# A change to a kernel

A Trainium2 kernel in raw Bass. Each change is traced through the code before it is run; then its result is given, and at the end why.

## The inputs

From the reference program:

~~~python
D_MODEL = 2048
BATCH = 1
SEQ = 256
DEPTH = 1
POOL_WINDOWS = (2, 4, 8, 16)
POOL_GROUPS = 4
POOL_GROUP_DIM = D_MODEL // 16
POOL_WIDTH = POOL_GROUPS * POOL_GROUP_DIM
GDN_HEAD_DIM = 128
GDN_HEADS = (3 * D_MODEL // 8) // GDN_HEAD_DIM
GDN_WIDTH = GDN_HEADS * GDN_HEAD_DIM
GDN_CONV = 4
GDN_CHUNK = 64
LRU_BLOCK_DIM = 128
LRU_WIDTH = D_MODEL - POOL_WIDTH - GDN_WIDTH
LRU_BLOCKS = LRU_WIDTH // LRU_BLOCK_DIM
LRU_CONV = 4
LRU_C = 8.0
IN_SIZES = (POOL_WIDTH, GDN_WIDTH, GDN_WIDTH, GDN_WIDTH, GDN_WIDTH, GDN_HEADS, GDN_HEADS, LRU_WIDTH, LRU_WIDTH)
IN_COLS = POOL_WIDTH + 4 * GDN_WIDTH + 2 * GDN_HEADS + 2 * LRU_WIDTH
D_FF = 3 * D_MODEL
FFN_CONV = 3
EPS = 1e-6
DEPTH_2 = 2
CHUNK = 64
Q_BLOCK = 128
N_BRANCH = 3
BRANCH_WIDTH = D_MODEL // 2
A_NOPE = 128
A_ROPE = 64
A_V = 128
A_HEADS = BRANCH_WIDTH // A_V
A_Q_RANK = D_MODEL // 4
A_KV_RANK = D_MODEL // 8
A_ROPE_THETA = 10000.0
B_DK = 64
B_DV = 128
B_HEADS = BRANCH_WIDTH // B_DV
B_ROT = B_DK // 4
def setup_inputs(seed=0):
    out = dict(first_inputs(seed))
    for name, value in second_inputs(seed + 1).items():
        if name != "x":
            out[name + "_2"] = value
    return out
def setup_inputs(seed=0):
    import zlib
    import numpy as np
    out = dict(_drawn_inputs(seed))
    spreads = {}
    factors = {'norm1_w': 3.225,
     'pool_b': 8.0,
     'gdn_norm_w': 5.776,
     'lru_conv_b': 2.809,
     'lru_ba': 8.0,
     'lru_bx': 8.0,
     'norm2_w': 3.378,
     'g_pre_2': 4.1,
     'a_g_cq_2': 8.0,
     'a_g_ckv_2': 8.0,
     'a_g_q_2': 8.0,
     'a_g_k_2': 8.0,
     'b_g_q_2': 8.0,
     'b_g_k_2': 8.0,
     'b_g_sub_2': 8.0,
     'c_g_q_2': 8.0,
     'c_g_k_2': 8.0,
     'c_rel_bias_2': 4.687}
    for name, (base, spread) in spreads.items():
        noise = np.random.default_rng([zlib.crc32(name.encode()), seed]).standard_normal(out[name].shape)
        drawn = base * np.exp(spread * noise) if base else spread * noise
        out[name] = jnp.asarray(drawn.astype(out[name].dtype))
    for name, factor in factors.items():
        out[name] = (out[name] * factor).astype(out[name].dtype)
    return out
~~~

## The kernel

This version passes the check below. Parts that the changes do not touch are left out, as marked.

~~~python
from contextlib import ExitStack
import concourse.bass as bass
import numpy as np
from concourse import mybir
F32 = mybir.dt.float32
F32R = mybir.dt.float32r
ALU = mybir.AluOpType
ACT = mybir.ActivationFunctionType
LN_EXP = "natural_log_exp_and_others"
GELU_TANH = "gelu_apprx_tanh_and_others"
SIGMOID = "sigmoid_and_others"
P = 128
# ... lines 13 to 17 left out
UNIT = KT * P
NEG = -1e30
POOL_WINDOWS = (2, 4, 8, 16)
GH = 6
# ... lines 22 to 28 left out
AB_COLS = (KT - 1) * 2 * GH + P
NL = 2
NH = 8
B_GDN, B_POOL, B_LRU, B_WOUT, B_FFN = 0, 6, 7, 10, 14
# ... lines 33 to 36 left out
for _name, _n in (("norm1", KT), ("norm2", KT), ("final", KT), ("gdn_conv", GH * 3 * 4), ("gdn_norm", 1),
                  ("lru_conv", LB * 4), ("lru_cb", LB), ("lru_ba", LB), ("lru_bx", LB), ("lru_lam", LB),
                  ("pool_b", 4), ("pool_scale", 4), ("ffn_conv", FT * 3), ("dt_bias", 2 * GH), ("a_log", 2 * GH), ("pre0", KT)):
# ... lines 40 to 72 left out
def shared_constants():
    t = np.arange(P)
    return np.concatenate([np.eye(P, dtype=np.float32), np.ones((P, P), np.float32),
# ... lines 76 to 80 left out
def build_program(nc, t, out):
    with ExitStack() as ctx:
        S = Semaphores(nc)
# ... lines 84 to 86 left out
        def at_least(eng, name, value):
            if isinstance(value, int) and value <= 0:
                return
            eng.wait_ge(S[name], value)
# ... lines 91 to 98 left out
        ident, ones, ones64 = shared[:, 0:P], shared[:, P:2 * P], shared[:, 2 * P:3 * P]
# ... lines 100 to 103 left out
        bank = [ctx.enter_context(nc.psum_tensor(f"bank{i}", [P, 512], F32)) for i in range(2)]
# ... lines 105 to 118 left out
        def split_hi_part(act, n, b, k, cols=UNIT):
            at_least(act, f"raw_full{b}", 16 * n + 16)
            at_least(act, "unit_done", 4 * n + b - 1)
            c = parts(cols)[k]
            act.activation(w_hi[:, b % 2, c], raw[:, b, c], ACT.Copy).then_inc(S["hi_done"], 1)
        def split_lo_part(dve, n, b, k, cols=UNIT):
            c = parts(cols)[k]
            dve.wait_ge(S["hi_done"], 8 * n + 2 * b + k + 1)
            dve.tensor_tensor(w_lo[:, b % 2, c], raw[:, b, c], w_hi[:, b % 2, c].bitcast(F32),
                              ALU.subtract).then_inc(S["lo_done"], 1)
        def split_lo(dve, n, b, cols=UNIT):
            for k in range(2):
                split_lo_part(dve, n, b, k, cols)
# ... lines 132 to 192 left out
        def sum_squares(pe, j, width=SEQ):
            pe.wait_ge(S["tile_acc"], (KT - 1) * (j + 1))
            pe.matmul(m[0][:, 0:width], ones, tn[:, 0, 0:width], start=True, stop=False)
# ... lines 196 to 198 left out
            pe.matmul(m[0][:, 0:width], ones, sqx[:, 1, 0:width], start=False, stop=True).then_inc(S["sum_mm"], 1)
# ... lines 200 to 209 left out
def first_block(nc, t, ctx, S, g):
    sb, at_least, first_tiles = g["sb"], g["at_least"], g["first_tiles"]
    load_unit, split_hi, split_hi_part, split_lo, split_lo_part, unit, unit_tiles, of = (
        g[k] for k in ("load_unit", "split_hi", "split_hi_part", "split_lo", "split_lo_part", "unit", "unit_tiles", "of"))
    x, h, ident, ones, eps = (g[k] for k in ("x", "h", "ident", "ones", "eps"))
    bank, m, shared, mixed = g["bank"], g["m"], g["shared"], g["mixed"]
# ... lines 216 to 219 left out
    with ExitStack() as scope:
# ... lines 221 to 233 left out
        beta, gate_g, gcum, bexpg, egd = (buf(n, [2, GH]) for n in ("beta", "gate_g", "gcum", "bexpg", "egd"))
        na = buf("na", 2 * GH)
        ab_sb = buf("ab_sb", [2, 2 * GH])
# ... lines 237 to 240 left out
        sq = buf("sq", [2, SEQ])
        w_ab = sq[:, :, :].rearrange("p k s -> p (k s)")[:, 0:AB_COLS]
        rs = buf("rs", [2, SEQ])
        q_t, k_t, expg, qdec = (buf(n, SEQ) for n in ("q_t", "k_t", "expg", "qdec"))
        kcols = buf("kcols", [6, P])
        gb = buf("gb", [4, P])
        dec = buf("dec", SEQ)
# ... lines 248 to 251 left out
        xm = buf("xm", [5, 2, P])
# ... lines 253 to 257 left out
        state = buf("state", P)
# ... lines 259 to 272 left out
        la, lt, lh = sig[:, 2:4, :], sq, rs
# ... lines 274 to 277 left out
        pd, py = sig, pre
# ... lines 279 to 301 left out
        def _(pool):
            pool.memset(eps[:, :], EPS).then_inc(S["eps_set"], 1)
            pool.memset(vn[:, :, :], 0.0).then_inc(S["vn_zero"], 1)
            pool.memset(xm[:, :, :, :], 0.0).then_inc(S["xm_zero"], 1)
# ... lines 306 to 310 left out
            for c in range(2, 8):
                pool.wait_ge(S["norm_sq"], c + 1)
                pool.wait_ge(S["norm_add"], c)
                pool.tensor_tensor(acc, acc, sqx[:, c % 2, :], ALU.add).then_inc(S["norm_add"], 1)
            pool.wait_ge(S["norm_add"], 8)
            pool.wait_ge(S["norm_mm"], 1)
            pool.dma_start(pool_w, t["pool_w"]).then_inc(S["pool_w_in"], 16)
            pool.dma_start(pcnt, t["pool_counts"]).then_inc(S["pool_c_in"], 16)
            def silu(i, k):
                pool.wait_ge(S["silu_r"], 4 * i + k + 1)
                pool.tensor_tensor(pre[:, k, :] if k < 3 else zs[:, :], pre[:, k, :], sig[:, k, :], ALU.mult).then_inc(S["silu"], 1)
            def gate_head(j):
                pool.wait_ge(S["silu"], 4 * j + 4)
                pool.wait_ge(S["oy"], j + 1)
                pool.tensor_tensor(oy[:, :], oy[:, :], zs[:, :], ALU.mult).then_inc(S["oz"], 1)
# ... lines 326 to 334 stand in the diff
            def gate_weights(i):
                at_least(pool, "gate_mm", 2 * i)
                pool.dma_start(gw[:, :, :, :], t["gw"][i, :, :, :, :]).then_inc(S["gw_in"], 16)
            def gated_input(i):
                pool.wait_ge(S["lru_g"], i + 1)
                pool.tensor_tensor(lg[i][:, :, 1, :], lg[i][:, :, 1, :], conv_of[i][:, :, :], ALU.mult).then_inc(S["lru_b"], 1)
            gate_weights(0)
            gate_weights(1)
            gated_input(0)
            gate_weights(2)
            gated_input(1)
            gated_input(2)
            add_squares(pool, 0)
            add_squares(pool, 1, 2 * SEQ)
        @block.scalar
        def _(act):
# ... lines 351 to 364 left out
                act.activation(ab_hi[:, :], w_ab, ACT.Copy).then_inc(S["ab_hi"], 1)
                act.wait_ge(S["norm_mm"], 1)
                act.activation(rn[:, :], m[0][:, 0:SEQ], ACT.Ln, bias=eps[:, 0:1], scale=1.0 / D).then_inc(S["norm_r"], 1)
                act.wait_ge(S["norm_r"], 1)
                act.activation(rn[:, :], rn[:, :], ACT.Exp, scale=-0.5).then_inc(S["norm_r"], 1)
            def sigmoid(i, b):
                act.wait_ge(S["silu_1p"], 4 * i + b + 1)
                act.activation(sig[:, b, :], sig[:, b, :], ACT.Ln).then_inc(S["silu_ln"], 1)
                act.wait_ge(S["silu_ln"], 4 * i + b + 1)
                act.activation(sig[:, b, :], sig[:, b, :], ACT.Exp, scale=-1.0).then_inc(S["silu_r"], 1)
            def take(i, b):
                act.wait_ge(S["u_done"], 4 * i + b + 1)
                at_least(act, ("k_normed", "k_normed", "kv_tr")[b], i)
                act.activation(pre[:, b, :], sig[:, b, :], ACT.Copy,
                               scale=vec("gdn_conv", i * 12 + 4 * b + 3)).then_inc(S["tap0"], 1)
# ... lines 380 to 397 stand in the diff
                        take(i, 0)
                        split_hi(act, i, 2)
                        activate(i, 0)
                        take(i, 1)
                        split_hi(act, i, 3)
                    elif k == 2:
# ... lines 404 to 419 stand in the diff
                    split_hi(act, B_POOL, 2)
                    split_hi(act, B_POOL, 3)
                elif k == 2:
                    split_hi(act, B_POOL + 1, 0)
            def norm_factor(j):
                act.wait_ge(S["qk_ss"], j + 1)
                act.activation(rs[:, :, :], m[0][:, :].rearrange("p (k s) -> p k s", k=2), ACT.Ln,
                               bias=eps[:, 0:1]).then_inc(S["qk_ln"], 1)
                act.wait_ge(S["qk_ln"], j + 1)
                act.activation(rs[:, :, :], rs[:, :, :], ACT.Exp, scale=-0.5).then_inc(S["qk_rs"], 1)
# ... lines 430 to 439 stand in the diff
                    for p in range(2):
                        act.activation(kcols[:, 2 * k + p, :], m[1][:, (src + p) * P:(src + p + 1) * P], ACT.Copy,
                                       scale=col[:, p, bass.ds(j, 1)]).then_inc(S["kcols"], 1)
                side(1)
                act.wait_ge(S["wu"], j + 1)
                act.activation(wu[:, :, :, :], m[1][:, :].rearrange("p (a k s) -> p a k s", a=2, k=2), ACT.Copy).then_inc(S["wu_sb"], 1)
# ... lines 446 to 463 stand in the diff
                if b == 0:
                    first_factor()
                take(0, b)
                activate(0, b)
                if b == 1:
                    split_hi(act, 0, 3)
                    act.wait_ge(S["sp_abs"], 1)
                    act.activation(sp_e[:, :], sp_t[:, :], ACT.Exp).then_inc(S["sp_e"], 1)
                    act.activation(beta[:, :, :], ab_sb[:, :, GH:2 * GH],
                                   ACT.Exp, scale=-1.0).then_inc(S["beta_e"], 1)
# ... lines 474 to 486 stand in the diff
            def gate_exponentials(i):
                if i > 0:
                    act.preload_act_table_set(LN_EXP)
                if i == 1:
                    act.wait_ge(S["mix_lo"], GH + 4)
                at_least(act, "lru_h", 2 * i - 2)
                for s in range(2):
                    act.wait_ge(S["gate_mm"], 2 * i + s + 1)
                    for k in range(2):
                        act.activation(lg[i][:, s, k, :], m[s][:, k * SEQ:(k + 1) * SEQ], ACT.Exp, scale=-1.0,
                                       bias=neg_b[:, bass.ds(k * LB + 2 * i + s, 1)]).then_inc(S["lru_ge"], 1)
            def decays(i):
                act.wait_ge(S["lru_g1"], i + 1)
                act.activation(lg[i], lg[i], ACT.Ln).then_inc(S["lru_gln"], 1)
                act.wait_ge(S["lru_gln"], i + 1)
                act.activation(lg[i], lg[i], ACT.Exp, scale=-1.0).then_inc(S["lru_g"], 1)
                act.wait_ge(S["lru_scales"], 2)
                act.wait_ge(S["lru_g"], i + 1)
                at_least(act, "lru_h", 2 * i)
                for s in range(2):
                    act.activation(la[:, s, :], lg[i][:, s, 0, :], ACT.Exp,
                                   scale=decay_cols[:, 2 * i + s:2 * i + s + 1]).then_inc(S["lru_a"], 1)
# ... lines 509 to 530 left out
            def blocks(i):
# ... lines 532 to 548 left out
                decays(i)
# ... lines 550 to 612 left out
        def _(dve):
# ... lines 614 to 620 left out
            def take(i, b):
# ... lines 622 to 624 left out
                at_least(dve, "silu", 4 * i if b == 3 else 4 * i + b - 3)
                scaled(dve, pre[:, 3, :] if b == 3 else sig[:, b, :], bank[b % 2]).then_inc(S["u_done"], 1)
            def tap(i, b, d):
                if d == 1:
                    dve.wait_ge(S["tap0"], 3 * i + b + 1)
                else:
                    dve.wait_ge(S["conv"], 9 * i + 3 * b + d - 1)
                dve.scalar_tensor_tensor(pre[:, b, d:], sig[:, b, 0:SEQ - d], vec("gdn_conv", i * 12 + 4 * b + 3 - d),
                                         pre[:, b, d:], ALU.mult, ALU.add).then_inc(S["conv"], 1)
            def one_plus(i, b):
                dve.wait_ge(S["silu_e"], 4 * i + b + 1)
                dve.tensor_scalar(sig[:, b, :], sig[:, b, :], 1e18, 1.0, ALU.min, ALU.add).then_inc(S["silu_1p"], 1)
            def gate_columns(j):
                at_least(dve, "grow", j)
                for p in range(2):
                    dve.tensor_scalar(gb[:, p, :], ones, gate_g[:, p, bass.ds(j, 1)], None, ALU.mult).then_inc(S["gb"], 1)
                    dve.tensor_scalar(gb[:, 2 + p, :], ones, beta[:, p, bass.ds(j, 1)], None, ALU.mult).then_inc(S["gb"], 1)
            def head_side(i):
# ... lines 643 to 649 stand in the diff
                        take(i, 0)
                    elif k == 2:
                        tap(i, 0, 1)
                    elif k == 3:
                        tap(i, 0, 2)
                        split_lo_part(dve, i, 2, 0)
                    elif k == 4:
                        tap(i, 0, 3)
                        split_lo_part(dve, i, 2, 1)
                    elif k == 5:
                        take(i, 1)
                        one_plus(i, 0)
                    elif k == 6:
                        tap(i, 1, 1)
                    elif k == 7:
                        tap(i, 1, 2)
# ... lines 666 to 671 stand in the diff
                        gate_columns(i)
                        take(i, 2)
                    elif k == 10:
                        tap(i, 2, 1)
                    elif k == 11:
                        tap(i, 2, 2)
                        tap(i, 2, 3)
                    elif k == 12:
                        split_lo(dve, i + 1, 0)
                    elif k == 13:
# ... lines 682 to 687 stand in the diff
                dve.wait_ge(S["unit_done"], 4 * B_POOL + b + 1)
                at_least(dve, "pool_d", b)
                scaled(dve, pu[:, PADW:], bank[b % 2]).then_inc(S["pool_u"], 1)
            def window_sum(b):
                w = POOL_WINDOWS[b]
                dve.wait_ge(S["pool_u"], b + 1)
                src, at, k = pu[:, :], 1, 0
                while at < w:
                    dst = pv[:, k % 2, :]
                    ins = dve.tensor_tensor(dst[:, PADW:], src[:, PADW:], src[:, PADW - at:PADW + SEQ - at], ALU.add)
                    ins.then_inc(S["pool_s"], 1)
                    pool_steps[0] += 1
                    dve.wait_ge(S["pool_s"], pool_steps[0])
                    src, at, k = dst, 2 * at, k + 1
                dve.tensor_tensor(pd[:, b, :], src[:, PADW:], pcnt[:, b, :], ALU.mult).then_inc(S["pool_m"], 1)
                dve.wait_ge(S["pool_m"], b + 1)
                dve.tensor_tensor(pd[:, b, :], pd[:, b, :], pu[:, PADW:], ALU.subtract).then_inc(S["pool_d"], 1)
# ... lines 705 to 711 stand in the diff
                    dve.wait_ge(S["pool_c_in"], 16)
                elif k == 2:
                    take_pool(0)
                elif k in (3, 4):
                    split_lo_part(dve, B_POOL, 2, k - 3)
                elif k == 5:
# ... lines 718 to 725 stand in the diff
                    take_pool(2)
                elif k == 12:
                    split_lo(dve, B_POOL + 1, 0)
                elif k == 13:
                    window_sum(2)
                elif k == 14:
                    take_pool(3)
                    window_sum(3)
            def qk_normed(j):
                dve.wait_ge(S["qk_rs"], j + 1)
                dve.scalar_tensor_tensor(q_t[:, :], pre[:, 0, :], float(P) ** -0.5, rs[:, 0, :], ALU.mult, ALU.mult).then_inc(S["q_normed"], 1)
# ... lines 737 to 755 stand in the diff
                dve.tensor_tensor(aa[:, :, :, :].rearrange(flat), m[3][:, :], dd[:, :, :, :].rearrange(flat),
                                  ALU.mult).then_inc(S["aa"], 1)
                dve.wait_ge(S["aa"], j + 1)
                dve.tensor_tensor(tu[:, 1, :, :], aa[:, 0, :, :], next_row.unsqueeze(1).broadcast_to([P, 2, P]),
                                  ALU.mult).then_inc(S["a1"], 1)
                dve.wait_ge(S["a1"], j + 1)
                dve.tensor_tensor(tu[:, 1, :, :], ident.unsqueeze(1).broadcast_to([P, 2, P]), tu[:, 1, :, :],
                                  ALU.subtract).then_inc(S["u1"], 1)
                dve.wait_ge(S["u1"], j + 1)
                turned()
                dve.wait_ge(S["expg"], j + 1)
                dve.tensor_tensor(qdec[:, :], q_t[:, :], expg[:, :], ALU.mult).then_inc(S["qdec"], 1)
                side("split")
                side(1)
                for lev in range(5):
                    k = 5 * j + lev
                    dve.wait_ge(S["lx"], k + 1)
                    b = 2 << lev
                    dve.tensor_tensor(low_blocks(xm[:, lev, :, :].rearrange("p k s -> p (k s)"), b),
                                      m[0][:, 0:P].rearrange("p (g c) -> p g c", c=b),
                                      level[lev].rearrange("p (g c) -> p g c", c=b), ALU.mult).then_inc(S["xm"], 1)
                    side(2 + lev)
# ... lines 778 to 781 left out
                    if lev < 4:
                        dve.wait_ge(S["tu"], k + 1)
                        turned()
                side(7)
                dve.wait_ge(S["wu_sb"], j + 1)
                for n in range(4):
                    r = slice(64 * (n % 2), 64 * (n % 2) + 64)
                    if n == 0:
                        dve.tensor_copy(vn[r, 0, :], wu[r, 1, 0, :]).then_inc(S["vn"], 1)
                    else:
                        dve.wait_ge(S["ws"], 3 * j + n)
                        dve.tensor_tensor(vn[r, n % 2, :], wu[r, 1, n // 2, :], m[2][r, 0:P], ALU.subtract).then_inc(S["vn"], 1)
                    side(8 + n)
                    if n < 3:
                        dve.wait_ge(S["ds"], 3 * j + n + 1)
                        if n == 0:
                            dve.tensor_copy(state[:, :], m[5][:, 0:P]).then_inc(S["state"], 1)
# ... lines 799 to 811 stand in the diff
                                  mixed[:, bass.ds(MIX_GDN + j, 1), 0:SEQ].bitcast(F32), ALU.subtract).then_inc(S["mix_lo"], 1)
                side(14)
            step = [0]
            def chain(ins):
                step[0] += 1
                ins.then_inc(S["gate_step"], 1)
                dve.wait_ge(S["gate_step"], step[0])
            def gate_logs():
                dve.wait_ge(S["ab_tok"], 1)
                chain(dve.tensor_copy(ab_sb[:, :, :].rearrange("p k c -> p (k c)"), m[1][:, 0:24]))
                chain(dve.tensor_tensor(sp_x[:, 0:12].rearrange("p (k c) -> p k c", k=2), ab_sb[:, :, 0:GH],
                                        vec("dt_bias").rearrange("p (k c) -> p k c", k=2), ALU.add))
                chain(dve.tensor_scalar(sp_x[:, 12:18], vec("lru_lam"), -1.0, None, ALU.mult))
                chain(dve.tensor_scalar(sp_r[:, :], sp_x[:, :], -1.0, None, ALU.mult))
                dve.tensor_tensor(sp_t[:, :], sp_x[:, :], sp_r[:, :], ALU.min).then_inc(S["sp_abs"], 1)
# ... lines 827 to 843 left out
            for b in range(3):
# ... lines 845 to 853 left out
                if b == 1:
                    dve.wait_ge(S["ab_mm"], 1)
                    dve.tensor_tensor(oy[0:2 * GH, :], m[1][0:2 * GH, 0:SEQ], rn[0:2 * GH, :], ALU.mult).then_inc(S["ab_rows"], 1)
                    split_lo(dve, 0, 3)
                    gate_logs()
            split_lo_part(dve, 1, 0, 0)
# ... lines 860 to 863 left out
            dve.wait_ge(S["gate_g"], 1)
            gate_columns(0)
            split_lo_part(dve, 1, 0, 1)
            take(0, 3)
            dve.wait_ge(S["gate_sums"], 1)
            dve.tensor_copy(sums[:, :], m[1][:, 32:60]).then_inc(S["sums_sb"], 1)
            qk_normed(0)
            dve.wait_ge(S["sums_sb"], 1)
            chain(dve.tensor_copy(gcum[:, :, :].rearrange("p k c -> p (k c)"), sums[:, 0:12]))
            dve.tensor_tensor(egd[:, :, :].rearrange("p k c -> p (k c)"), sums[:, 16:28],
                              gcum[:, :, :].rearrange("p k c -> p (k c)"), ALU.subtract).then_inc(S["gd"], 1)
            dve.wait_ge(S["exp_gc"], 1)
            bex = bexpg[:, :, :].rearrange("p k c -> p (k c)")
            dve.tensor_tensor(bex, bex, bflat, ALU.mult).then_inc(S["bexpg"], 1)
            dve.wait_ge(S["masks_in"], 16)
# ... lines 879 to 884 stand in the diff
            def pooled(b):
                dve.wait_ge(S["pool_mm"], b + 1)
                dve.tensor_scalar(py[:, b, :], m[b % 2][:, 0:SEQ], vec("pool_b", b), vec("pool_scale", b), ALU.add,
                                  ALU.mult).then_inc(S["pool_y"], 1)
            def pooled_lo(b):
                dve.wait_ge(S["mix_hi"], GH + b + 1)
                dve.tensor_tensor(mixed[:, MIX_POOL + b, SEQ:2 * SEQ], py[:, b, :], mixed[:, MIX_POOL + b, 0:SEQ].bitcast(F32),
                                  ALU.subtract).then_inc(S["mix_lo"], 1)
            def take_x(i, s):
                dve.wait_ge(S["unit_done"], 4 * (B_LRU + i) + s + 1)
                at_least(dve, "lconv", 3 * (2 * i + s) - 3)
                scaled(dve, lru_in[s], bank[s]).then_inc(S["lru_u"], 1)
            def conv(i, s):
                blk = 2 * i + s
                dve.wait_ge(S["ltap0"], blk + 1)
# ... lines 900 to 923 left out
            def recur(i):
                dve.wait_ge(S["lru_bi"], i + 1)
                at_least(dve, "mix_lo", GH + 4 + i)
# ... lines 927 to 931 left out
            def recur_lo(i):
                dve.wait_ge(S["mix_hi"], GH + 4 + i + 1)
# ... lines 934 to 968 left out
            split_lo_part(dve, B_WOUT, 1, 0)
            inputs(LB // 2 - 1)
            split_lo_part(dve, B_WOUT, 1, 1)
# ... lines 972 to 1033 left out
        def _(pe):
            def tr(out_, in_):
                return pe.transpose(out_, in_, ident)
            def free(i, b):
                at_least(pe, "u_done", 4 * i + b - 1)
            def free_pool(i, b):
                if b < 2:
                    free(i, b)
                else:
                    pe.wait_ge(S["pool_u"], b - 1)
            def filler(n, free, first=0):
                at = [8 * first]
                def fill(pieces):
                    for _ in range(pieces):
                        b, k = at[0] // 8, at[0] % 8
                        if k == 0:
                            free(n, b)
# ... lines 1051 to 1061 stand in the diff
                    pe.matmul(m[2][:, p * P:(p + 1) * P], gb[:, p, :], upto, start=True, stop=True)
# ... lines 1063 to 1069 stand in the diff
                at_least(pe, "wu_sb", j)
                for p in range(2):
                    tr(m[1][:, p * P:(p + 1) * P], k_t[:, p * P:(p + 1) * P])
                for p in range(2):
                    mm = tr(m[1][:, (2 + p) * P:(3 + p) * P], pre[:, 2, p * P:(p + 1) * P])
                mm.then_inc(S["kv_tr"], 1)
                at_least(pe, "oy", j)
                for p in range(2):
                    c = slice(p * P, (p + 1) * P)
                    pe.matmul(m[3][:, c], k_t[:, c], k_t[:, c], start=True, stop=True)
                for p in range(2):
# ... lines 1081 to 1087 stand in the diff
                    pe.wait_ge(S["t_turned"], k + 1)
                    b = 2 << lev
                    for p in range(2):
                        mm = pe.matmul(m[0][:, p * GC:(p + 1) * GC].rearrange("p (g c) -> p g c", c=b), aa[:, 0, p, :],
                                       low_blocks(tu[:, 0, p, :], b), start=True, stop=True)
                    mm.then_inc(S["lx"], 1)
                    fill(1)
                    pe.wait_ge(S["xm_zero"], 1)
                    pe.wait_ge(S["xm"], k + 1)
                    for p in range(2):
# ... lines 1098 to 1104 stand in the diff
                    pe.matmul(m[1][:, p * P:(p + 1) * P], kcols[:, 2 + p, :], tu[:, 1, p, :], start=True, stop=True)
                for p in range(2):
                    mm = pe.matmul(m[1][:, SEQ + p * P:SEQ + (p + 1) * P], tu[:, 1, p, :], kcols[:, 4 + p, :], start=True, stop=True)
                mm.then_inc(S["wu"], 1)
                fill(2)
                pe.wait_ge(S["wu_sb"], j + 1)
                pe.wait_ge(S["qdec"], j + 1)
                pe.wait_ge(S["vn_zero"], 1)
                for n in range(4):
                    p, hf = n // 2, n % 2
                    c = slice(GC * n, GC * n + GC)
                    if n:
                        pe.wait_ge(S["state"], 3 * j + n)
                        pe.matmul(m[2][:, 0:P], wu[:, 0, p, :], state[:, :], start=True, stop=True).then_inc(S["ws"], 1)
                        pe.matmul(m[3][:, c], state[:, :], qdec[:, c], start=True, stop=False)
                        fill(1)
                    pe.wait_ge(S["vn"], 4 * j + n + 1)
                    if n < 3:
                        pe.matmul(m[5][:, 0:P], kcols[:, p, :], vn[:, hf, :], start=True, stop=True).then_inc(S["ds"], 1)
                    mm = pe.matmul(m[3][:, c], vn[:, hf, :], aa[:, 1, p, GC * hf:GC * hf + GC], start=n == 0, stop=True)
                    if n < 3:
# ... lines 1126 to 1134 stand in the diff
            for e in range(2):
                last = pe.matmul(m[0][:, 0:SEQ], ones, tn[:, 0, e * SEQ:(e + 1) * SEQ], start=e == 0, stop=e == 1)
            last.then_inc(S["norm_mm"], 1)
            fill = filler(0, free, 1)
            fill(8)
            pe.wait_ge(S["ab_lo"], 1)
            for k in range(KT):
                c = slice(2 * GH * k, 2 * GH * k + P)
                a_hi, a_lo = of(h)(k)
                pe.matmul(m[1][:, 0:SEQ], ab_hi[:, c], a_hi, start=k == 0, stop=False)
                pe.matmul(m[1][:, 0:SEQ], ab_hi[:, c], a_lo, start=False, stop=False)
                last = pe.matmul(m[1][:, 0:SEQ], ab_lo[:, c], a_hi, start=False, stop=k == KT - 1)
            last.then_inc(S["ab_mm"], 1)
            fill(4)
            pe.wait_ge(S["ab_rows"], 1)
            for tok in range(2):
# ... lines 1151 to 1166 stand in the diff
                pe.wait_ge(S["pool_d"], b + 1)
                at_least(pe, "pool_y", b - 1)
                pe.matmul(m[b % 2][:, 0:SEQ], pool_w[:, b, :], pd[:, b, :], start=True, stop=True).then_inc(S["pool_mm"], 1)
            def gates(i):
                pe.wait_ge(S["lconv"], 6 * i + 6)
                pe.wait_ge(S["pool_y"], 4)
                pe.wait_ge(S["gw_in"], 16 * i + 16)
                at_least(pe, "lru_ge", 4 * i)
                for s in range(2):
                    for k in range(2):
                        mm = pe.matmul(m[s][:, k * SEQ:(k + 1) * SEQ], gw[:, s, k, :], conv_of[i][:, s, :], start=True, stop=True)
                    mm.then_inc(S["gate_mm"], 1)
            def blocks(i):
                n = B_LRU + i
                for b in range(2):
                    if i == 0:
# ... lines 1183 to 1203 left out
            def first_out(b, k0, k1):
                pe.wait_ge(S["gr"], LB - 1 + b)
                pe.wait_ge(S["mix_lo"], GH + 4 + LB // 2 - (1 if k1 < KT else 0))
# ... lines 1207 to 1276 left out
def layer_constants():
    def table(dim, theta, order):
# ... lines 1279 to 1281 left out
        cos, sin = np.ones((P, SEQ), f), np.zeros((P, SEQ), f)
# ... lines 1283 to 1291 left out
def hybrid_layers(nc, t, out, ctx, S, g):
    sb, at_least, first_tiles = g["sb"], g["at_least"], g["first_tiles"]
    load_unit, split_hi, split_lo, split_lo_part, unit, unit_tiles, of = (
        g[k] for k in ("load_unit", "split_hi", "split_lo", "split_lo_part", "unit", "unit_tiles", "of"))
    x, h, ident, ones, ones64, eps, shared = (g[k] for k in ("x", "h", "ident", "ones", "ones64", "eps", "shared"))
    bank, m, sqx, tn, rn, mid = (g[k] for k in ("bank", "m", "sqx", "tn", "rn", "mixed"))
# ... lines 1298 to 1301 left out
    with ExitStack() as scope:
# ... lines 1303 to 1325 left out
        sq, rs = sqx[:, 0, :].rearrange("p (k s) -> p k s", k=2), sqx[:, 1, :].rearrange("p (k s) -> p k s", k=2)
# ... lines 1327 to 1459 left out
        def _(pool):
# ... lines 1461 to 1470 left out
            for l in range(NL):
# ... lines 1472 to 1486 left out
                def low_squares(T, part, row, at):
                    pool.wait_ge(S["h_ss"], T)
                    for k in range(2):
                        pool.wait_ge(S[f"bank{k}"], at)
                        src = pre[:, row + 3 * k, :]
                        pool.tensor_tensor(sq[:, k, :], src, src, ALU.mult).then_inc(S["sq_full"], 1)
                    pool.wait_ge(S["sq_full"], 2 * part + 2)
                    pool.wait_ge(S["h_sq"], 2 * T + 2)
                    pool.tensor_tensor(sq_lo[:, :, :], sq, sq_hi[:, :, :].bitcast(F32), ALU.subtract).then_inc(S["sq_lo"], 1)
# ... lines 1496 to 1531 left out
        def _(act):
# ... lines 1533 to 1547 left out
            def squares(T, k, src, dst):
                act.wait_ge(S["h_ss"], T)
                act.activation(dst[:, k, :], src, ACT.Square).then_inc(S["h_sq"], 1)
# ... lines 1551 to 1584 left out
            def pair_hooks(l, j, k):
                T, pair = head_no(l, BR_A, 2 * j), l * (NH // 2) + j
                if k == 0:
# ... lines 1588 to 1590 left out
                    squares(T + 1, 0, pre[:, 1, :], sq)
                    squares(T + 1, 1, pre[:, 4, :], sq)
# ... lines 1593 to 1630 left out
            def pair_body(l, i, hooks):
                n, pair = base(l) + L_A + i, l * (NH // 2) + i
                T = head_no(l, BR_A, 2 * i)
                for b in range(4):
# ... lines 1635 to 1645 left out
                    if b == 2:
# ... lines 1647 to 1649 left out
                        squares(T, 0, bank[0][:, 0:SEQ], sq)
                        act.activation(pre[:, 0:2, :], bank[0][:, :].rearrange("p (k s) -> p k s", k=2), ACT.Copy).then_inc(S["bank0"], 1)
                    else:
                        squares(T, 1, bank[1][:, 0:SEQ], sq)
# ... lines 1654 to 1663 left out
            def head_body(l, br, two, e, hooks):
                i = 2 * two + e
                n, T = base(l) + (L_B, L_C)[br - 1] + i, head_no(l, br, i)
                for b in range(4):
# ... lines 1668 to 1671 left out
                    if b == 1:
                        for k in range(2):
                            act.wait_ge(S[f"bank{k}"], 2 * (n - N_FIRST) + 1)
                            squares(T, k, pre[:, 3 * k, :], sq_hi)
# ... lines 1676 to 1767 left out
        def _(dve):
# ... lines 1769 to 1910 left out
            def pair_body(l, i, hooks):
                n, pair = base(l) + L_A + i, l * (NH // 2) + i
                for b in range(4):
# ... lines 1914 to 1916 left out
                    else:
                        split_lo_part(dve, n + 1, 0, 0)
                        hooks(b)
                        split_lo_part(dve, n + 1, 0, 1)
# ... lines 1921 to 2067 left out
        def _(pe):
# ... lines 2069 to 2072 left out
            def norm(T, part=None, at=0, l=0, B=0):
                pe.wait_ge(S["h_sq"], 2 * T + 2)
                pe.wait_ge(S["h_ln"], T)
                if part is None:
                    pe.matmul(m[0][:, :], ones, sq.rearrange("p k s -> p (k s)"), start=True, stop=True).then_inc(S["h_ss"], 1)
# ... lines 2078 to 2233 left out
            for l in range(NL):
                n0 = base(l)
                def latent_sum(part):
                    if part < 2:
                        at_least(pe, "lat_ln", 3 * l + part)
                        pe.wait_ge(S["lat_acc"], 4 * l + (3, 4)[part])
                        pe.matmul(m[0][:, part * SEQ:(part + 1) * SEQ], ones, y[:, (8, 12)[part], :], start=True,
# ... lines 2241 to 2303 left out
def first_layout(i):
# ... lines 2305 to 2321 left out
    conv = i["gdn_conv_w"][0].reshape(4, 3, GH, P).transpose(3, 2, 1, 0).reshape(P, -1)
    lconv = i["lru_conv_w"][0].reshape(4, LB, P).transpose(2, 1, 0).reshape(P, -1)
    fconv = i["ffn_conv_w"][0].reshape(3, FT, P).transpose(2, 1, 0).reshape(P, -1)
    def tokens(v):
        return np.broadcast_to(cat([v, v])[None], (P, 2 * GH))
# ... lines 2327 to 2333 left out
    return {"x": i["x"][0].T.reshape(KT, P, SEQ).transpose(1, 0, 2), "w1": w1, "v1": v1,
            "w_ab": np.pad(cat([a, bt], 1).reshape(KT, P, 2 * GH).transpose(1, 0, 2).reshape(P, -1),
                           ((0, 0), (0, AB_COLS - KT * 2 * GH))), "gw": gw,
# ... lines 2337 to 2395 left out
~~~

## The check

Each version is built for the chip and then run in the instruction-level simulator with its race detector on. The run must end, and the outputs must be finite and agree with the reference within bounds. A version can fail by a data race, a semaphore race, a deadlock, NaN or inf, wrong values, a read of memory that it has not written, or a refusal by the build. The simulator fills memory that was never written with NaN and refuses most reads of bytes that still belong to an earlier tile.

## Change 1, to the kernel above

~~~diff
--- before.py
+++ after.py
@@ -326,9 +326,10 @@
             for k in range(4):
                 silu(0, k)
             with pool.Fori(1, GH) as i:
-                for k in range(3):
-                    silu(i, k)
+                silu(i, 0)
+                silu(i, 1)
                 gate_head(i - 1)
+                silu(i, 2)
                 pool.wait_ge(S["oz"], i)
                 silu(i, 3)
             gate_head(GH - 1)
@@ -380,18 +381,18 @@
             def take_z(i):
                 act.wait_ge(S["u_done"], 4 * i + 4)
                 act.activation(sig[:, 3, :], pre[:, 3, :], ACT.Exp, scale=-1.0).then_inc(S["silu_e"], 1)
-            def activate(i, b):
+            def inverse_sigmoid(i, b):
                 act.wait_ge(S["conv"], 9 * i + 3 * b + 3)
                 act.activation(sig[:, b, :], pre[:, b, :], ACT.Exp, scale=-1.0).then_inc(S["silu_e"], 1)
+            def activate(i, b):
+                inverse_sigmoid(i, b)
                 sigmoid(i, b)
             def squares(i):
                 act.wait_ge(S["silu"], 4 * i + 2)
                 act.activation(sq[:, :, :], pre[:, 0:2, :], ACT.Square).then_inc(S["qk_sq"], 1)
             def head_side(i):
                 def side(k):
-                    if k == "split":
-                        split_hi_part(act, i, 1, 0)
-                    elif k == 0:
+                    if k == 0:
                         split_hi_part(act, i, 1, 1)
                         sigmoid(i - 1, 3)
                     elif k == 1:
@@ -404,16 +405,17 @@
                         activate(i, 1)
                         take(i, 2)
                         split_hi(act, i + 1, 0)
+                        squares(i)
                     elif k == 3:
-                        squares(i)
-                        activate(i, 2)
-                    else:
+                        inverse_sigmoid(i, 2)
+                    elif k == 4:
+                        sigmoid(i, 2)
+                        split_hi_part(act, i + 1, 1, 0)
+                    elif k == 5:
                         take_z(i)
                 return side
             def pool_side(k):
-                if k == "split":
-                    split_hi_part(act, B_POOL, 1, 0)
-                elif k == 0:
+                if k == 0:
                     split_hi_part(act, B_POOL, 1, 1)
                     sigmoid(GH - 1, 3)
                 elif k == 1:
@@ -430,10 +432,10 @@
             def decay_rows(j):
                 act.wait_ge(S["grow"], j + 1)
                 act.activation(expg[:, :], m[2][:, 0:SEQ], ACT.Exp).then_inc(S["expg"], 1)
-            def mix(j, side, more=True):
-                side("split")
+            def decay_exponentials(j):
                 act.wait_ge(S["dec"], 2 * j + 2)
                 act.activation(dec[:, :], dec[:, :], ACT.Exp).then_inc(S["edec"], 1)
+            def mix(j, side, more=True):
                 side(0)
                 act.wait_ge(S["kv_tr"], j + 1)
                 for k, (src, col) in enumerate(((0, egd), (0, bexpg), (2, beta))):
@@ -446,18 +448,20 @@
                 side(2)
                 act.wait_ge(S["o_done"], j + 1)
                 act.activation(osq[:, :], m[3][:, 0:SEQ], ACT.Square).then_inc(S["osq"], 1)
+                if more:
+                    decay_rows(j + 1)
                 act.wait_ge(S["oss"], j + 1)
                 act.activation(ors[:, :], m[4][:, 0:SEQ], ACT.Ln, bias=eps[:, 0:1], scale=1.0 / P).then_inc(S["oln"], 1)
                 act.wait_ge(S["oln"], j + 1)
                 act.activation(ors[:, :], ors[:, :], ACT.Exp, scale=-0.5).then_inc(S["ors"], 1)
                 side(3)
                 if more:
+                    decay_exponentials(j + 1)
                     norm_factor(j + 1)
                 act.wait_ge(S["oz"], j + 1)
                 act.activation(mixed[:, bass.ds(MIX_GDN + j, 1), 0:SEQ], oy[:, :].unsqueeze(1), ACT.Copy).then_inc(S["mix_hi"], 1)
-                if more:
-                    decay_rows(j + 1)
                 side(4)
+                side(5)
             for b in range(3):
                 if b < 2:
                     split_hi(act, 0, b + 1)
@@ -474,13 +478,15 @@
                     act.activation(na[:, :], vec("a_log"), ACT.Exp).then_inc(S["a_exp"], 1)
                     squares(0)
                     split_hi(act, 1, 0)
+            decay_rows(0)
             norm_factor(0)
-            decay_rows(0)
             take_z(0)
             act.wait_ge(S["sums_sb"], 1)
             act.activation(bexpg[:, :, :], sums[:, 0:12].rearrange("p (k c) -> p k c", k=2), ACT.Exp).then_inc(S["exp_gc"], 1)
             act.wait_ge(S["gd"], 1)
             act.activation(egd[:, :, :], egd[:, :, :], ACT.Exp).then_inc(S["egd"], 1)
+            decay_exponentials(0)
+            split_hi_part(act, 1, 1, 0)
             with act.Fori(1, GH) as i:
                 mix(i - 1, head_side(i))
             mix(GH - 1, pool_side, False)
@@ -643,7 +649,6 @@
                 def side(k):
                     if k == 0:
                         one_plus(i - 1, 3)
-                        split_lo_part(dve, i, 1, 0)
                     elif k == "split":
                         split_lo_part(dve, i, 1, 1)
                     elif k == 1:
@@ -666,6 +671,7 @@
                         split_lo_part(dve, i, 3, 0)
                     elif k == 8:
                         tap(i, 1, 3)
+                    elif k == "state":
                         split_lo_part(dve, i, 3, 1)
                     elif k == 9:
                         one_plus(i, 1)
@@ -682,6 +688,7 @@
                         one_plus(i, 2)
                     elif k == 14:
                         take(i, 3)
+                        split_lo_part(dve, i + 1, 1, 0)
                 return side
             pool_steps = [0]
             def take_pool(b):
@@ -705,7 +712,6 @@
             def pool_side(k):
                 if k == 0:
                     one_plus(GH - 1, 3)
-                    split_lo_part(dve, B_POOL, 1, 0)
                 elif k == "split":
                     split_lo_part(dve, B_POOL, 1, 1)
                     dve.wait_ge(S["pads"], 2)
@@ -718,8 +724,10 @@
                     window_sum(0)
                 elif k == 6:
                     take_pool(1)
-                elif k in (7, 8):
-                    split_lo_part(dve, B_POOL, 3, k - 7)
+                elif k == 7:
+                    split_lo_part(dve, B_POOL, 3, 0)
+                elif k == "state":
+                    split_lo_part(dve, B_POOL, 3, 1)
                 elif k == 9:
                     window_sum(1)
                 elif k == 11:
@@ -737,19 +745,20 @@
                 dve.tensor_tensor(k_t[:, :], pre[:, 1, :], rs[:, 1, :], ALU.mult).then_inc(S["k_normed"], 1)
             def turned():
                 dve.transpose(tu_flat[:, 0:SEQ], tu_flat[:, SEQ:2 * SEQ]).then_inc(S["t_turned"], 1)
-            def mix(j, side, more=True):
+            def decays(j):
                 dve.wait_ge(S["grow"], j + 1)
-                dve.wait_ge(S["expg"], j + 1)
                 for p in range(2):
                     dve.tensor_scalar(dec[:, p * P:(p + 1) * P], m[2][:, p * P:(p + 1) * P],
                                       gcum[:, p, bass.ds(j, 1)], 0.0, ALU.subtract, ALU.min).then_inc(S["dec"], 1)
-                side(0)
+            def decay_blocks(j):
                 dve.wait_ge(S["edec"], j + 1)
                 dec2 = dec[:, :].rearrange("p (k s) -> p k s", k=2)
                 dve.tensor_tensor(dd[:, 1, :, :], dec2, upto.unsqueeze(1).broadcast_to([P, 2, P]), ALU.mult).then_inc(S["decm"], 1)
                 dve.wait_ge(S["decm"], j + 1)
                 dve.tensor_tensor(dd[:, 0, :, :], dd[:, 1, :, :], m[2][:, SEQ:2 * SEQ].rearrange("p (k s) -> p k s", k=2),
                                   ALU.mult).then_inc(S["decb"], 1)
+            def mix(j, side, more=True):
+                side(0)
                 dve.wait_ge(S["decb"], j + 1)
                 dve.wait_ge(S["kkq"], j + 1)
                 flat = "p a k s -> p (a k s)"
@@ -799,13 +808,18 @@
                         else:
                             dve.scalar_tensor_tensor(state[:, :], state[:, :], expg[:, GC * n + GC - 1:GC * n + GC],
                                                      m[5][:, 0:P], ALU.mult, ALU.add).then_inc(S["state"], 1)
+                    if n == 0:
+                        side("state")
                 side(12)
+                if more:
+                    decays(j + 1)
                 dve.wait_ge(S["ors"], j + 1)
                 at_least(dve, "mix_hi", j)
                 dve.scalar_tensor_tensor(oy[:, :], m[3][:, 0:SEQ], vec("gdn_norm"), ors[:, :], ALU.mult,
                                          ALU.mult).then_inc(S["oy"], 1)
                 side(13)
                 if more:
+                    decay_blocks(j + 1)
                     qk_normed(j + 1)
                 dve.wait_ge(S["mix_hi"], j + 1)
                 dve.tensor_tensor(mixed[:, bass.ds(MIX_GDN + j, 1), SEQ:2 * SEQ], oy[:, :].unsqueeze(1),
@@ -879,6 +893,9 @@
             dve.wait_ge(S["xm_zero"], 1)
             dve.wait_ge(S["bexpg"], 1)
             dve.wait_ge(S["egd"], 1)
+            decays(0)
+            decay_blocks(0)
+            split_lo_part(dve, 1, 1, 0)
             with dve.Fori(1, GH) as i:
                 mix(i - 1, head_side(i))
             mix(GH - 1, pool_side, False)
@@ -1051,11 +1068,7 @@
                         unit_tiles(pe, n, b, of(h), bank[b % 2][:, 0:SEQ], 2 * k, 2 * k + 2)
                         at[0] += 1
                 return fill
-            def mix(j, fill):
-                pe.wait_ge(S["qk_sq"], j + 1)
-                at_least(pe, "xm", 5 * j)
-                pe.matmul(m[0][:, :], ones, sq[:, :, :].rearrange("p k s -> p (k s)"), start=True, stop=True).then_inc(S["qk_ss"], 1)
-                fill(2)
+            def decay_sums(j):
                 pe.wait_ge(S["gb"], 4 * j + 4)
                 at_least(pe, "vn", 4 * j)
                 for p in range(2):
@@ -1063,7 +1076,11 @@
                 for p in range(2):
                     mm = pe.matmul(m[2][:, SEQ + p * P:SEQ + (p + 1) * P], gb[:, 2 + p, :], ident, start=True, stop=True)
                 mm.then_inc(S["grow"], 1)
-                fill(2)
+            def mix(j, fill, more=True):
+                pe.wait_ge(S["qk_sq"], j + 1)
+                at_least(pe, "xm", 5 * j)
+                pe.matmul(m[0][:, :], ones, sq[:, :, :].rearrange("p k s -> p (k s)"), start=True, stop=True).then_inc(S["qk_ss"], 1)
+                fill(4)
                 pe.wait_ge(S["k_normed"], j + 1)
                 pe.wait_ge(S["silu"], 4 * j + 3)
                 pe.wait_ge(S["sums_sb"], 1)
@@ -1081,7 +1098,7 @@
                     c = slice(p * P, (p + 1) * P)
                     mm = pe.matmul(m[3][:, SEQ + p * P:SEQ + (p + 1) * P], k_t[:, c], q_t[:, c], start=True, stop=True)
                 mm.then_inc(S["kkq"], 1)
-                fill(5)
+                fill(4)
                 at_least(pe, "oln", j)
                 for lev in range(5):
                     k = 5 * j + lev
@@ -1098,7 +1115,7 @@
                         mm = pe.matmul(m[4][:, p * GC:(p + 1) * GC].rearrange("p (g c) -> p g c", c=b), xm[:, lev, p, :],
                                        high_blocks(tu[:, 1, p, :], b), start=True, stop=True)
                     mm.then_inc(S["ltu"], 1)
-                    fill(2 if lev < 2 else 1)
+                    fill(2 if lev < 4 else 1)
                 pe.wait_ge(S["tu"], 5 * j + 5)
                 pe.wait_ge(S["kcols"], 6 * j + 6)
                 for p in range(2):
@@ -1126,9 +1143,11 @@
                         fill(1)
                 mm.then_inc(S["o_done"], 1)
                 fill(1)
+                if more:
+                    decay_sums(j + 1)
                 pe.wait_ge(S["osq"], j + 1)
                 pe.matmul(m[4][:, 0:SEQ], ones, osq[:, :], start=True, stop=True).then_inc(S["oss"], 1)
-                fill(2)
+                fill(1)
             unit(pe, 0, 0, of(h), [(bank[0][:, 0:SEQ], 0, KT, True, True)], normed(pe, 0))
             pe.wait_ge(S["const_in"], 16)
             pe.wait_ge(S["norm_add"], 8)
@@ -1151,16 +1170,18 @@
                 last = pe.matmul(m[1][:, 12 * tok:12 * tok + 12], oy[0:2 * GH, tok * P:(tok + 1) * P],
                                  ident[0:2 * GH, 0:2 * GH], start=True, stop=True)
             last.then_inc(S["ab_tok"], 1)
-            fill(12)
+            fill(11)
             pe.wait_ge(S["masks_in"], 16)
             pe.wait_ge(S["gate_g"], 1)
             flat = gate_g[:, :, :].rearrange("p k c -> p (k c)")
             pe.matmul(m[1][:, 32:44], upto, flat, start=True, stop=True)
             pe.matmul(m[1][:, 44:48], upto, flat[:, 0:4], start=True, stop=True)
             pe.matmul(m[1][:, 48:60], g["ones64"], flat, start=True, stop=True).then_inc(S["gate_sums"], 1)
+            fill(1)
+            decay_sums(0)
             with pe.Fori(1, GH) as i:
                 mix(i - 1, filler(i, free))
-            mix(GH - 1, filler(B_POOL, free_pool))
+            mix(GH - 1, filler(B_POOL, free_pool), False)
             def pooled(b):
                 pe.wait_ge(S["pool_w_in"], 16)
                 pe.wait_ge(S["oss"], GH)
~~~

### Trace

1. Hunks in order.
- Pool: `gate_head(i - 1)` moves ahead of `silu(i, 2)` (`silu`, `oz`, `zs`, `pre`).
- ACT: `activate` splits into `inverse_sigmoid` plus `sigmoid`. `squares(i)` moves to side 2, the sigmoid of b=2 to side 4, `take_z` to side 5, and the hi half of part (i+1,1,0) to side 4.
- ACT `mix`: the `dec` exponential becomes `decay_exponentials(j + 1)` after side 3, and `decay_rows(j + 1)` moves ahead of the `oss` wait (`m[2]`, `expg`).
- ACT prologue: `decay_rows(0)` comes first, and `decay_exponentials(0)` and a hi part are added.
- DVE: lo part (i,1,0) moves to the previous head's side 14, and part (i,3,1) to a new side "state".
- DVE `mix`: its head becomes `decays` and `decay_blocks` (`m[2]`, `dec`, `dd`), issued one head early. `dve.wait_ge(S["expg"], j + 1)` is removed.
- PE: `decay_sums` is split out (`m[2]`, `grow`), and the fill counts change.

2. Fill counts. Old head: 2+2+5, levels 5 + (2+2+1+1+1) = 12, then 2, 6, 1, 2, which is 32. New head: 4+4, levels 5 + 9 = 14, then 2, 6, 1, 1, which is 32. The prologue filler starts at piece 8: 8+4+11+1 = 24. Every unit is fully issued.

3. Do the fills reach a piece before its weights can exist? Piece 8 (b=1) falls at level 0. Its lo halves come from side 14 of the previous head and from side "split", both before the DVE's level loop. Piece 16 (b=2) falls after `ltu` at level 2. The DVE gives parts at sides 3 and 4, after `xm` of levels 1 and 2, which the PE has already fed. Piece 24 (b=3) follows n=0. The DVE gives part 1 at side "state", which needs `ds` of n=0, issued before that fill. No cycle here.

4. Order of `hi_done` and `lo_done`. ACT does (i+1,0) at side 2, (i+1,1,0) at side 4, and (i+1,1,1) at the next side 0. The DVE does (i+1,0) at side 12, (i+1,1,0) at side 14, and (i+1,1,1) at "split". The order stays monotonic, so the formula `8 * n + 2 * b + k + 1` still names the right part. The overwritten slot is guarded by `at_least(act, "unit_done", 4 * n + b - 1)`: for (i+1,1) that is 4i+4, meaning unit (i,3) is done. At i=5 the next unit is 6 = `B_POOL`, and `pool_side` has dropped its part 0 accordingly.

5. Could ACT and Pool deadlock? Side 2's `squares(i)` needs `silu` 4i+2, that is Pool `silu(i, 1)`, which now comes before `gate_head(i - 1)`. That gate head needs `oy`, which the DVE writes after `ors`. ACT then waits for `oz`, which no longer sits behind `silu(i, 2)`. `sigmoid(i, 2)` at side 4 needs `one_plus(i, 2)` at DVE side 13, which stands ahead of the DVE's `mix_hi` wait. Closed by `pool.wait_ge(S["oz"], i)` following the gate head.

6. Could the early decays deadlock? At the end of head j the PE issues `decay_sums(j + 1)`, needing `gb` 4j+8 (DVE side 9) and `vn` 4j+4. `grow` j+2 follows, then the DVE `decays(j + 1)` before its `ors` wait, then `edec`, then `decay_blocks`. ACT's `norm_factor(j + 1)` needs `qk_ss` from the PE's next head, whose `qk_sq` came at side 2. At j=0 the DVE reaches `decays(0)` after `egd`, and the PE has `gb` 4 earlier. All waits can be met. For j=5 `more` is False on all three engines.

7. Does the early `decay_sums` overwrite live data? `m[2][:, 0:P]` of head j is last read by `vn` n=3, covered by `at_least(pe, "vn", 4 * j)` with j+1. The upper half was read by `decay_blocks(j)`, earlier on the DVE than those `vn` increments. `gb` is protected by `at_least(dve, "grow", j)`.

8. Is `expg` overwritten early? `decay_rows(j + 1)` waits for `grow` j+2, which follows `vn` 4j+4, which follows the state update n=2, the last reader of `expg`. Closed. `dec` and `dd` of head j were consumed before `aa`, far earlier.

9. The removed wait `dve.wait_ge(S["expg"], j + 1)`. A second one stands before `qdec`, so the value of `expg` is still ordered. What else did the first one order? ACT `decay_rows` reads `m[2][:, 0:SEQ]`, and DVE `decays` reads `m[2][:, p * P:(p + 1) * P]`: one bank, all four quadrants. Formerly `expg` put the ACT read before the DVE read. Now both wait only on `grow` j+1.

10. Head 0: ACT issues `decay_rows(0)`, and later `egd`; ScalarE is strict FIFO. The DVE waits `egd` 1 before `decays(0)`, so the pair is ordered.

11. Head 1, inside `mix(0)`: ACT waits `o_done` 1, does `osq`, then `decay_rows(1)` on `grow` 2. The DVE does side 12 (lo halves of the next unit), then `decays(1)` on `grow` 2. Is there any indirect edge from this ACT read to the DVE? The latest ACT signal the DVE has consumed at side 12 is `hi_done` from `split_hi(act, i + 1, 0)` at ACT side 2, before `decay_rows(1)`. The `ors` wait comes after `decays`. In the other direction, ACT waits for `dec` only after `decay_rows`. Nothing orders the two reads, and the same holds for heads 2 to 5.

12. The Trainium skill's PSUM page states that two engines on one bank and quadrant at once raise `PSUM_COLLISION`, ScalarE read against VectorE read included, and that colliding reads mostly return wrong data. So read against read is not exempt. Overlap depends on whether the DVE's lo halves delay it past the ACT read, and no semaphore fixes that.

13. Weighing. Counts, slots, lifetimes and progress all close. The open place is the unordered ACT and DVE pair on `m[2]` from head 1 on, left by the removed `expg` wait. It is a PSUM bank conflict that is possible on the schedule and ordered by nothing. No earlier fault competes, so the forecast is a data race of the bank-conflict kind. The doubt left is whether two reads are reported when they do not meet in time.

Verdict before the run: it fails with a data race (chance of passing: 36 in 100).

### Result

The version failed with a data race.

~~~text
PsumBankConflict: PSUM bank conflict (core 0): DVE READ(m2) and the earlier Activation READ(m2) both use PSUM bank 4, partitions 0-31, and nothing orders them: the earlier instruction is Activation instruction #89 and engine DVE is only synchronized with Activation instructions through #86.
Prior Instruction I-506 : ACT Activation wait:S[grow]>=R[Activation_tmp_487] out=[dt.float32@expg_set:[[256, 128], [1, 256]]] in=[dt.float32@m2_set:[[512, 128], [1, 256]], 0, 1, 0] func=ActivationFunctionType.Exp  update:S[expg]++1
Current Instruction I-1996 : DVE TensorScalarPtr out=[dt.float32@dec_set:[[256, 128], [1, 128]]] in=[dt.float32@m2_set:[[512, 128], [1, 128]], dt.float32@gcum_set:R[DVE_tmp_1997][[12, 128], [1, 1]], 0] op0=AluOpType.subtract reverse0=False op1=AluOpType.min reverse1=False apply_transpose=False is_tensor_scalar_addr=False is_scalar_tensor_tensor=False is_tensor_tensor_scan=False negate_second_output=False  update:S[dec]++1
~~~

## Trying a fix

Steps 9 and 11 found this fault: DVE `TensorScalarPtr` in `decays` and Activation #89, `decay_rows`, both read `m2`, bank 4, while DVE is synchronized only through Activation #86. The repair must put the ACT read first: the removed `expg` wait returns inside `decays`.

~~~diff
--- before.py
+++ after.py
@@ -748,4 +748,5 @@
             def decays(j):
                 dve.wait_ge(S["grow"], j + 1)
+                dve.wait_ge(S["expg"], j + 1)
                 for p in range(2):
                     dve.tensor_scalar(dec[:, p * P:(p + 1) * P], m[2][:, p * P:(p + 1) * P],
~~~

`expg` is raised by the `decay_rows` read itself, so every DVE read of `m[2]` in `decays` and `decay_blocks` now follows it. The new risk is a deadlock. ACT issues `decay_rows(j + 1)` before its `oss` and `dec` waits and needs only `o_done` and `grow`, both reached without DVE `decays(j + 1)`, so no cycle forms. Head 0 is already ordered by `egd`. What remains is a second conflict that the first one hid in the reordered heads. Chance of passing: 87 in 100.

The patched version passed the check.

The pass confirms the order that was missing, and that the wait brings no deadlock or second fault in the simulator; the patched version was not run on a chip. The patch cures the fault. It gives up only the overlap of the two reads; the early decays stay, and head 0 was already ordered by `egd`. The ACT read did not have to come first: for heads 1 to 5 the code would also allow the opposite order, with ACT waiting for the `dec` increments of `decays(j + 1)` before `decay_rows(j + 1)`. For head 0 such a wait would deadlock, because the DVE reaches `decays(0)` only after `egd`, which ACT issues after `decay_rows(0)`. The opposite order was not run.

## Why change 1 failed

The rule comes from the message and the Trainium skill's PSUM page: accesses by two engines to one bank and quadrant must be ordered, two reads included. Before the change, `dve.wait_ge(S["expg"], j + 1)` at the head of DVE `mix` supplied that order. A chip can be harmed: when the two reads overlap, the page gives `PSUM_COLLISION` and mostly wrong data. How often they would overlap here is not run.

The trace in hindsight. Steps 9 and 11 decided it: the removed `expg` wait, then the search for another edge, which stops at the `hi_done` of ACT side 2. Step 10 agrees with the message: the accused ACT instruction waits on a register value, so it is a loop copy, not head 0.

Two steps give a loose reason. In step 5 Pool's `oz` wait keeps `silu(i, 3)` from overwriting `zs` too early; it does not bring progress, which follows from the order of the instructions. In step 8 `dd` is not consumed before `aa`: the `aa` product is its last reader.

The result settles the doubt left in step 13: the checker reports two reads because nothing orders them. The pass of the patched version, with its one added wait, agrees with steps 2 to 8 on progress and lifetimes in the simulator.

To carry over. When a block is moved earlier and a wait is dropped because its value is still awaited later, check what else that wait ordered. Two engines reading one PSUM bank in the same quadrant after the same producer need an order between their reads.
